# A change to a kernel

A Trainium2 kernel in Tile. Each change is traced through the code before it is run; then its result is given, and at the end why.

## The inputs

From the reference program:

~~~python
D_MODEL = 1024
BATCH = 1
SEQ = 1024
DEPTH = 1
N_HEADS = 8
N_KV_HEADS = 2
HEAD_DIM = 64
ATTN_WIDTH = N_HEADS * HEAD_DIM
KV_WIDTH = N_KV_HEADS * HEAD_DIM
WINDOW = 128
ATTN_BLOCK = 128
CONV_CH = 512
CONV_WIDTH = 31
Q_END = ATTN_WIDTH
K_END = Q_END + KV_WIDTH
V_END = K_END + KV_WIDTH
CONV_END = V_END + 2 * CONV_CH
IN_WIDTH = CONV_END + 2 * D_MODEL
N_EXPERTS = 32
TOP_K = 4
D_EXPERT = D_MODEL
SWIGLU_ALPHA = 1.702
SWIGLU_LIMIT = 7.0
MOE_BLOCK = 128
LN_EPS = 1e-5
DEEPNORM_ALPHA = (2 * DEPTH) ** 0.25
DEEPNORM_BETA = (8 * DEPTH) ** -0.25
kernel_name = "hybrid_swa_sink_conformer_moe_deepnorm"
_drawn_inputs = setup_inputs
def setup_inputs(seed: int = 0) -> dict:
    key = jax.random.key(seed)
    ks = jax.random.split(key, 24)
    def nrm(k, shape, scale):
        return jax.random.normal(k, shape, jnp.float32) * scale
    x = nrm(ks[0], (BATCH, SEQ, D_MODEL), 1.0)
    col_scale = jnp.ones((IN_WIDTH,), jnp.float32).at[K_END:V_END].set(DEEPNORM_BETA)
    w_in = nrm(ks[1], (DEPTH, D_MODEL, IN_WIDTH), D_MODEL ** -0.5) * col_scale
    b_in = nrm(ks[2], (DEPTH, IN_WIDTH), 0.02)
    attn_sinks = nrm(ks[3], (DEPTH, N_HEADS), 0.5)
    w_attn_br = nrm(ks[4], (DEPTH, ATTN_WIDTH, D_MODEL), ATTN_WIDTH ** -0.5 * DEEPNORM_BETA)
    conv_w = nrm(ks[5], (DEPTH, CONV_WIDTH, CONV_CH), CONV_WIDTH ** -0.5)
    conv_b = nrm(ks[6], (DEPTH, CONV_CH), 0.02)
    conv_ln_g = 1.0 + nrm(ks[7], (DEPTH, CONV_CH), 0.02)
    conv_ln_b = nrm(ks[8], (DEPTH, CONV_CH), 0.02)
    w_conv_br = nrm(ks[9], (DEPTH, CONV_CH, D_MODEL), CONV_CH ** -0.5 * DEEPNORM_BETA)
    b_conv_br = nrm(ks[10], (DEPTH, D_MODEL), 0.02)
    w_o = nrm(ks[11], (DEPTH, D_MODEL, D_MODEL), D_MODEL ** -0.5 * DEEPNORM_BETA)
    ln1_g = 1.0 + nrm(ks[12], (DEPTH, D_MODEL), 0.02)
    ln1_b = nrm(ks[13], (DEPTH, D_MODEL), 0.02)
    w_router = nrm(ks[14], (DEPTH, D_MODEL, N_EXPERTS), D_MODEL ** -0.5)
    b_router = nrm(ks[15], (DEPTH, N_EXPERTS), 0.01)
    w_up = nrm(ks[16], (DEPTH, N_EXPERTS, D_MODEL, 2 * D_EXPERT), D_MODEL ** -0.5)
    b_up = nrm(ks[17], (DEPTH, N_EXPERTS, 2 * D_EXPERT), 0.02)
    w_down = nrm(ks[18], (DEPTH, N_EXPERTS, D_EXPERT, D_MODEL), D_EXPERT ** -0.5 * DEEPNORM_BETA)
    b_down = nrm(ks[19], (DEPTH, N_EXPERTS, D_MODEL), 0.02)
    ln2_g = 1.0 + nrm(ks[20], (DEPTH, D_MODEL), 0.02)
    ln2_b = nrm(ks[21], (DEPTH, D_MODEL), 0.02)
    return {"x": x, "w_in": w_in, "b_in": b_in, "attn_sinks": attn_sinks, "w_attn_br": w_attn_br,
            "conv_w": conv_w, "conv_b": conv_b, "conv_ln_g": conv_ln_g, "conv_ln_b": conv_ln_b,
            "w_conv_br": w_conv_br, "b_conv_br": b_conv_br, "w_o": w_o, "ln1_g": ln1_g, "ln1_b": ln1_b,
            "w_router": w_router, "b_router": b_router, "w_up": w_up, "b_up": b_up,
            "w_down": w_down, "b_down": b_down, "ln2_g": ln2_g, "ln2_b": ln2_b}
def setup_inputs(seed=0):
    import zlib
    import numpy as np
    out = dict(_drawn_inputs(seed))
    spreads = {}
    factors = {'b_in': 5.049,
     'attn_sinks': 8.0,
     'conv_b': 5.464,
     'conv_ln_g': 7.29,
     'conv_ln_b': 8.0,
     'b_conv_br': 3.73,
     'b_router': 4.316,
     'b_up': 8.0,
     'b_down': 6.532,
     'ln2_g': 2.951,
     'ln2_b': 2.749}
    for name, (base, spread) in spreads.items():
        noise = np.random.default_rng([zlib.crc32(name.encode()), seed]).standard_normal(out[name].shape)
        drawn = base * np.exp(spread * noise) if base else spread * noise
        out[name] = jnp.asarray(drawn.astype(out[name].dtype))
    for name, factor in factors.items():
        out[name] = (out[name] * factor).astype(out[name].dtype)
    return out
~~~

## The kernel

This version passes the check below. Parts that the changes do not touch are left out, as marked.

~~~python
import math
from contextlib import ExitStack
import concourse.bass as bass
import concourse.tile as tile
from concourse import mybir
from concourse.masks import make_identity
from concourse._compat import with_exitstack
F32 = mybir.dt.float32
F32R = mybir.dt.float32r
BF16 = mybir.dt.bfloat16
I32 = mybir.dt.int32
U32 = mybir.dt.uint32
# ... lines 13 to 15 left out
PSUM = bass.MemoryType.PSUM
DRAM = bass.MemoryType.DRAM
P = 128
S = 1024
D = 1024
NB = 8
KC = 8
NE = 32
TOPK = 4
# ... lines 25 to 32 left out
SIGC = float(1.0 / (1.0 + math.exp(-SWA * LIM)))
NPX = 64
NSL = 24
COLS = 6
LNK = 0
SPL = (1, 0)
FIRST = 3
NORD = 7
MID = 16
T_AT, RT, LOG, SEL = (18, 22), 2, 6, 9
TQ = 9
TA, TB, TC, TD, TE = 0, 2, 3, 7, 2
AHEAD = 6
BROW, BC, ACTB, XG = 2, 3, 3, 3
V_AT, S_AT = (2, 3, 4, 5, 7), (0, 3)
CAPS = [320, 288, 256, 256, 256, 256, 192, 192, 192, 160, 160, 160, 160, 128, 128, 128,
        128, 128, 128, 96, 96, 96, 96, 96, 96, 64, 64, 64, 64, 64, 64, 64]
# ... lines 50 to 55 stand in the diff
                              ln1_b, w_router, b_router, w_up, b_up, w_down, b_down, ln2_g, ln2_b, out):
    nc = tc.nc
    x, w_in, b_in = x[0], w_in[0], b_in
    w_attn_br, w_conv_br, w_o = w_attn_br[0], w_conv_br[0], w_o[0]
    conv_w, w_router = conv_w[0], w_router[0]
    w_up, b_up, w_down, b_down = w_up[0], b_up[0], w_down[0], b_down[0]
    out = out[0]
    const = ctx.enter_context(tc.tile_pool(name="const", bufs=1))
    dram = ctx.enter_context(tc.tile_pool(name="dram", bufs=1, space=DRAM))
    ident = const.tile([P, P], F32, name="ident")
    make_identity(nc, ident)
    eps_t = const.tile([P, 1], F32, name="eps_t")
    nc.vector.memset(eps_t, EPS)
    hd = dram.tile([S + P, D], F32, name="hd")
    yd = dram.tile([S + P, D], F32, name="yd")
    bud = {w: dram.tile([NE, 2 * D], F32, name=f"bud{w}") for w in (P, 32)}
    xti = dram.tile([P, 2], I32, name="xti")
    tab = dram.tile([NE * TR, 2], F32, name="tab")
    def split(hi, lo, src):
        nc.scalar.activation(hi, src, AF.Copy)
        nc.vector.tensor_tensor(lo, src, hi.bitcast(F32), op=ALU.subtract)
# ... lines 77 to 80 left out
    def acc(name):
        return ps.tile([P, 512], F32, name=name, tag="acc", bufs=5)
    def trp(name):
        return ps.tile([P, 512], F32, name=name, tag="tr", bufs=3)
    class Expert:
        def __init__(self, pfx, cap, ev, idx, fast=True):
            self.pfx, self.cap, self.ev = pfx, cap, ev
            self.m, self.gi, self.si = idx
            full, rest = divmod(cap, P)
            self.blocks = [(P, i * P) for i in range(full)]
            c = full * P
            for w in (64, 32):
                if rest & w:
                    self.blocks.append((w, c))
                    c += w
            self.nb = len(self.blocks)
            self.split = fast and full > 0
            self.keep = any(w < P for w, c in self.blocks)
            self.raw, self.held, self.hi, self.lo, self.bias = {}, {}, {}, {}, {}
            self.xg, self.x = {}, {}
# ... lines 101 to 104 left out
        def t(self, tag, name, shape, dt=F32, bufs=2):
            return mo.tile(list(shape), dt, name=f"{self.pfx}{name}", tag=tag, bufs=bufs)
        def fetch(self, row=None):
            if row is None:
                row = self.ev(nc.gpsimd) * TR
            for i, (w, c) in enumerate(self.blocks):
                for g in range(P // w):
                    nc.gpsimd.dma_start(self.m[g * w:(g + 1) * w, i, :], tab[bass.ds(row + c, w), :])
        def indices(self):
            r = slice(0, self.nb)
            nc.vector.tensor_copy(self.gi[:, r], self.m[:, r, 0])
            for i, (w, c) in enumerate(self.blocks):
                if w < P:
                    nc.vector.tensor_scalar(self.si[:, i:i + 1], self.m[:, i, 0:1], float(P // w),
                                            (g32 if w == 32 else g64), op0=ALU.mult, op1=ALU.add)
        def gather(self, i):
            w = self.blocks[i][0]
            xg = self.xg[i] = self.t("xg", f"xg{i}", [P, D], bufs=XG)
            nc.gpsimd.indirect_dma_start(out=xg[:w, :], out_offset=None, in_=hd[:, :],
                                         in_offset=bass.IndirectOffsetOnAxis(ap=self.gi[:w, i:i + 1], axis=0))
        def x_T(self, i):
            w = self.blocks[i][0]
            if w == P and self.split:
                self.x[i] = tuple(self.t(f"x{a}{w}", f"x{a}{i}", [P, KC, w], F32R) for a in "hl")
            else:
                self.x[i] = (self.t(f"xh{w}", f"xr{i}", [P, KC, w]),)
            n = 4 if w == P else 8
            for k0 in range(0, KC, n):
                t = trp(f"{self.pfx}xt{i}{k0}")
                for k in range(n):
                    nc.tensor.transpose(t[:, k * w:(k + 1) * w], self.xg[i][:w, (k0 + k) * P:(k0 + k + 1) * P],
                                        ident[:w, :w])
                tv = t[:, :n * w].rearrange("p (k t) -> p k t", k=n)
                if len(self.x[i]) == 2:
                    split(self.x[i][0][:, k0:k0 + n, :], self.x[i][1][:, k0:k0 + n, :], tv)
                else:
                    nc.scalar.activation(self.x[i][0][:, k0:k0 + n, :], tv, AF.Copy)
        def load(self, s):
            ev = self.ev()
            self.raw[s], self.held[s] = [], []
            for h in range(2):
                raw = self.wslot(s, f"w{s}{h}")
                if s < 8:
                    v, k = s // 4, 2 * (s % 4) + h
                    src = w_up[bass.ds(ev, 1), k * P:(k + 1) * P, v * S:(v + 1) * S]
                else:
                    src = w_down[bass.ds(ev, 1), (s - 8) * 256:(s - 7) * 256, :].rearrange(
                        "e (p j) n -> p (e j) n", j=2)[:, h, :]
                nc.sync.dma_start(raw, src)
                self.raw[s].append(raw)
        def wslot(self, s, name, dt=F32):
# ... lines 156 to 159 left out
            self.held[s].append(i)
            return mo.tile([P, D], dt, name=f"{self.pfx}{name}", tag=f"W{i}", bufs=1)
        def split_w(self, s, h):
            if self.split:
# ... lines 164 to 166 left out
                if not self.keep:
                    wraw.add(self.held[s][0])
                    wfree.append(self.held[s].pop(0))
                self.hi.setdefault(s, []).append(hi)
                self.lo.setdefault(s, []).append(lo)
        def load_row(self, u):
            if any(w == P for w, c in self.blocks):
                row = self.brow[u] = self.t("brow", f"br{u}", [1, 512], bufs=BROW)
                nc.gpsimd.dma_start(row, bud[P][bass.ds(self.ev(nc.gpsimd), 1), u * 512:(u + 1) * 512])
        def load_bias(self, v):
            for i, (w, c) in enumerate(self.blocks):
                if w < P:
                    ng = P // w
                    bg = self.bias[v, i] = self.t(f"bg{w}", f"bg{i}{v}", [P, 8 * w])
                    src = bud[P if w == 64 else 32][bass.ds(self.ev(nc.gpsimd), 1), v * S:(v + 1) * S].rearrange(
                        "e (g n) -> e g n", g=ng)
                    for g in range(ng):
                        nc.gpsimd.dma_start(bg[g * w:(g + 1) * w], src[:, g].to_broadcast([w, 8 * w]))
        def bias_of(self, u):
            if u in self.brow:
                bc = self.t("bc", f"bc{u}", [P, 512], bufs=BC)
                nc.gpsimd.partition_broadcast(bc, self.brow.pop(u))
                for i, (w, c) in enumerate(self.blocks):
                    if w == P:
                        self.bias[u // 2, i, u % 2] = bc
        def mm(self, s, before=None):
            if s < 8 and s % 4 == 0 or s == 8:
                self.acc = [[acc(f"{self.pfx}{'d' if s == 8 else 'u'}{s}{i}{h}") for h in range(2 if w == P else 1)]
                            for i, (w, c) in enumerate(self.blocks)]
            raw, hi, lo = self.raw.pop(s), self.hi.pop(s, None), self.lo.pop(s, None)
            for i, (w, c) in enumerate(self.blocks):
                if before:
                    before(i)
                lhs = self.x[i] if s < 8 else self.aT[i]
                ng = P // w
                for kk in range(2):
                    k = 2 * (s % 4) + kk if s < 8 else 2 * (s - 8) + kk
                    st, sp = k == 0, k == KC - 1
                    if w == P and self.split:
                        terms = [(lhs[0], hi[kk]), (lhs[0], lo[kk]), (lhs[1], hi[kk])]
                    else:
                        terms = [(lhs[0], raw[kk])]
                    if w == P:
                        for h in range(2):
                            for j, (a, b) in enumerate(terms):
                                nc.tensor.matmul(self.acc[i][h], a[:, k, :], b[:, h * 512:(h + 1) * 512],
                                                 start=st and j == 0, stop=sp and j == len(terms) - 1)
                    else:
                        for j, (a, b) in enumerate(terms):
                            for g in range(ng):
                                if s < 8 and w == 32:
                                    rhs = b.rearrange("p (a f b t) -> p a b f t", a=2, b=2, t=2)[:, g // 2, g % 2]
                                else:
                                    rhs = b[:, g * 8 * w:(g + 1) * 8 * w]
                                nc.tensor.matmul(self.acc[i][0][g * w:(g + 1) * w, :8 * w], a[:, k, :], rhs,
                                                 start=st and j == 0, stop=sp and j == len(terms) - 1)
            wfree.extend(self.held.pop(s))
        def swiglu(self, v, i, h=0):
            w = self.blocks[i][0]
# ... lines 226 to 229 left out
            nc.vector.tensor_tensor(tt, self.acc[i][h][:, :n], self.bias[(v, i, h) if w == P else (v, i)], op=ALU.add)
            sg = self.t("sg", f"sg{v}{i}{h}", [P, n // 2])
            nc.scalar.activation(sg, tt[:, 0::2], AF.Sigmoid, scale=SWA)
            ln = tt[:, 1::2]
            nc.vector.tensor_scalar(ln, ln, 1.0 - LIM, 1.0 + LIM, op0=ALU.max, op1=ALU.min)
            nc.vector.scalar_tensor_tensor(ln, tt[:, 0::2], LIM, ln, op0=ALU.min, op1=ALU.mult)
            nc.vector.scalar_tensor_tensor(self.act[v, i][:, h * 256:h * 256 + n // 2], sg, SIGC, ln, op0=ALU.min,
                                           op1=ALU.mult)
        def swiglus(self, v):
            for i, (w, c) in enumerate(self.blocks):
                for h in range(2 if w == P else 1):
                    self.swiglu(v, i, h)
        def act_T(self, v, i):
            w = self.blocks[i][0]
            if v == 0:
                if w == P and self.split:
                    self.aT[i] = tuple(self.t(f"a{a}{w}", f"a{a}{i}", [P, KC, w], F32R) for a in "hl")
                else:
                    self.aT[i] = (self.t(f"ah{w}", f"ar{i}", [P, KC, w]),)
            t = trp(f"{self.pfx}aT{i}{v}")
            nq = w // 32
            k0 = 4 * v
            av = self.act[v, i].rearrange("p (g f j) -> p g j f", f=P, j=min(w // 32, 2))
            for q in range(nq):
                nc.tensor.transpose(t[:, q * P:(q + 1) * P], av[:, q // 2, q % 2, :] if w == P else av[:, 0, q, :],
                                    ident)
            if w == 64:
                tv = t[:, :2 * P].rearrange("p (j g t) -> p g j t", j=2, g=2)
                dst = [a[:, k0:k0 + 4, :].rearrange("p (g j) t -> p g j t", g=2) for a in self.aT[i]]
            else:
                tv = t[:, :nq * P].rearrange("p (k t) -> p k t", t=w)
                dst = [a[:, k0:k0 + 4, :] for a in self.aT[i]]
            if len(dst) == 2:
                split(dst[0], dst[1], tv)
            else:
                nc.scalar.activation(dst[0], tv, AF.Copy)
        def scale_out(self, i):
            w = self.blocks[i][0]
            n = D * w // P
            ys = self.ys[i] = self.t(f"ys{w}", f"ys{i}", [P, n])
            for h, a in enumerate(self.acc[i]):
                m = min(n, 512)
                nc.scalar.activation(ys[:, h * m:(h + 1) * m], a[:, :m], AF.Copy, scale=self.m[:, i, 1:2])
        def scatter(self):
            for i, (w, c) in enumerate(self.blocks):
                nc.gpsimd.indirect_dma_start(out=yd.rearrange("t (c d) -> (t c) d", c=P // w),
                                             out_offset=bass.IndirectOffsetOnAxis(
                                                 ap=(self.gi if w == P else self.si)[:, i:i + 1], axis=0),
                                             in_=self.ys.pop(i), in_offset=None, compute_op=ALU.add)
    with ExitStack() as dctx:
        dn = dctx.enter_context(tc.tile_pool(name="dn", bufs=1))
        wctx = ExitStack()
        wp = wctx.enter_context(tc.tile_pool(name="wp", bufs=2))
# ... lines 283 to 287 left out
            return ps.tile([P, 512], F32, name=name, tag="mm", bufs=3)
# ... lines 289 to 293 left out
        class Unit:
            def __init__(self, name, srcs, nk, y, post):
                self.name, self.srcs, self.nk, self.y, self.post_of = name, srcs, nk, y, post
            def load(self):
                self.raw = wp.tile([P, self.nk, P], F32, name="wraw" + self.name, tag="wraw", bufs=2)
                for dst, src in self.srcs:
                    nc.sync.dma_start(self.raw[dst], src)
# ... lines 301 to 304 left out
            def mm(self, h, hooks={}):
                t = mmps(f"{self.name}_{h}")
                yh, yl = self.y()
                for k in range(self.nk):
                    if k in hooks:
                        hooks[k]()
                    mm3(t, self.wh[:, k, :], self.wl[:, k, :], yh[k][:, halves[h]], yl[k][:, halves[h]], k == 0,
                        k == self.nk - 1)
                self.o = getattr(self, "o", []) + [t]
# ... lines 314 to 325 left out
        QM = dn.tile([P, KC, S], F32, name="qkv", tag="QM")
# ... lines 327 to 352 left out
        A, SG = [], {}
# ... lines 354 to 364 left out
        GT, M, GB = {}, [], {}
# ... lines 366 to 371 left out
        def post_ya(c):
            def post(h, sl, t):
                if not M:
                    M.append(dn.tile([P, KC, S], F32, name="merged", tag="QM"))
# ... lines 376 to 453 left out
        it = slot("C2", "it", shape=(96, tq, 2))
# ... lines 455 to 506 left out
        C = []
# ... lines 508 to 533 left out
        def scores(b, cs=(0, 2)):
            k0, W = keys(b)
# ... lines 536 to 553 left out
        def softmax(b):
            k0, W = keys(b)
# ... lines 556 to 563 left out
            for j in range(8):
                nc.scalar.activation(sc[j][:, :W], sc[j][:, :W], AF.Exp, bias=nm[:, j:j + 1],
                                     accum_out=dsum[:, j:j + 1])
            DS[b] = es, dsum
        def normalise(b):
            k0, W = keys(b)
# ... lines 570 to 681 left out
        todo = {30: [lambda: taps(8)], 31: [ln_sums], 32: [ln_center, ln_squares], 33: [ln_sumsq], 34: [ln_rstd],
# ... lines 683 to 725 left out
        M = M[0]
        wctx.close()
        wp = dctx.enter_context(tc.tile_pool(name="wp2", bufs=2, reuse_waits="tile"))
        rt = ctx.enter_context(tc.tile_pool(name="rt", bufs=1, side="right", reuse_waits="tile"))
        LG = []
        for i, ap in enumerate((ln1_g, ln1_b)):
            row = slot(f"C{i}", f"lrow{i}", shape=(1, D))
            nc.sync.dma_start(row, ap)
            bc = slot(f"A{i}", f"lbc{i}")
# ... lines 735 to 747 left out
        before = rt.tile([P, P], BF16, name="before")
        nc.gpsimd.memset(before, 1.0)
        nc.gpsimd.affine_select(before, before, pattern=[[1, P]], compare_op=ALU.is_gt, fill=0.0, base=0,
                                channel_multiplier=-1)
# ... lines 752 to 754 left out
               rt.tile([P, NE, 4], I32, name="si"))
# ... lines 756 to 770 left out
        nc.gpsimd.tensor_scalar(ida, ident, ALPHA, None, op0=ALU.mult)
# ... lines 772 to 783 left out
        MS, ST, RG, WO, YB, DST = {}, {}, {}, {}, {}, {}
# ... lines 785 to 798 left out
                ST[b] = wp.tile([P, 2, 6], F32, name=f"st{b}", tag="st")
            WO[b, h] = t
        def wo_post(b, h):
            sl = halves[h]
            nc.vector.scalar_tensor_tensor(HB[b][:, sl], HB[b][:, sl], ALPHA, WO[b, h], op0=ALU.mult, op1=ALU.add)
            nc.vector.bn_stats(ST[b][:, h, :], HB[b][:, sl])
        def ln1(b, mid=None):
            hb = HB[b]
            mv = wp.tile([P, 2], F32, name=f"mv{b}", tag="mv")
            nc.vector.bn_aggr(mv, ST[b])
            rstd = wp.tile([P, 1], F32, name=f"rstd{b}", tag="rstd")
            nc.scalar.activation(rstd, mv[:, 1:2], AF.Sqrt, bias=eps_t)
            if mid:
                mid()
            nc.vector.reciprocal(rstd, rstd)
            for sl in halves:
                nc.vector.scalar_tensor_tensor(hb[:, sl], hb[:, sl], mv[:, 0:1], LG[0][:, sl], op0=ALU.subtract, op1=ALU.mult)
                nc.vector.scalar_tensor_tensor(hb[:, sl], hb[:, sl], rstd, LG[1][:, sl], op0=ALU.mult, op1=ALU.add)
# ... lines 817 to 820 left out
        def route_T(b, is_=range(2)):
# ... lines 822 to 824 left out
            for i in is_:
                t = ps.tile([P, 512], F32, name=f"hTp{b}{i}", tag="s", bufs=2)
                for k in range(4):
                    nc.tensor.transpose(t[:, k * P:(k + 1) * P], HB[b][:, (4 * i + k) * P:(4 * i + k + 1) * P], ident)
                nc.scalar.activation(hT[:, 4 * i:4 * i + 4, :], t.rearrange("p (k t) -> p k t", k=4), AF.Copy)
        def route(b):
            hT = HT.pop(b)
            t = ps.tile([P, 512], F32, name=f"lgp{b}", tag="o", bufs=1)
            for k in range(KC):
                g = slice(k % 4 * NE, (k % 4 + 1) * NE)
# ... lines 835 to 838 left out
        def select(b):
            t, part = LGP.pop(b)
# ... lines 841 to 844 left out
            ng, ex, es = sm(b, "ng", [1]), sm(b, "ex", [TOPK]), sm(b, "esum", [1])
            nc.vector.max(top, lgt)
            nc.vector.tensor_scalar(ng, top[:, 0:1], -1.0, None, op0=ALU.mult)
            nc.scalar.activation(ex, top[:, :TOPK], AF.Exp, bias=ng, accum_out=es)
# ... lines 849 to 851 left out
            nc.vector.tensor_tensor(e4, iota0[:, None, :].to_broadcast([P, TOPK, NE]),
                                    tif[:, :, None].to_broadcast([P, TOPK, NE]), op=ALU.is_equal)
            nc.vector.tensor_reduce(mk, e4.rearrange("p k e -> p e k"), axis=AX.X, op=ALU.add)
# ... lines 855 to 857 left out
            else:
                (nc.vector if b < NB - 1 else nc.gpsimd).tensor_tensor(CM[:, b + 1, :], CM[:, b, :], mk, op=ALU.add)
            RG[b] = (e4, ex, es, tif)
        def rank(b):
            e4, ex, es, tif = RG[b]
# ... lines 863 to 866 left out
            nc.vector.reciprocal(es, es)
            nc.vector.tensor_scalar(REC[:, b, :, 1], ex, es, None, op0=ALU.mult)
            e4r, rk, dst = sm(b, "e4r", [TOPK, NE]), sm(b, "rk", [TOPK]), sm(b, "dst", [TOPK], I32)
            nc.vector.tensor_tensor(e4r, e4, t[:, None, :NE].to_broadcast([P, TOPK, NE]), op=ALU.mult)
            nc.vector.tensor_reduce(rk, e4r, axis=AX.X, op=ALU.add)
            nc.vector.scalar_tensor_tensor(dst, tif, float(TR), rk, op0=ALU.mult, op1=ALU.add)
            RG[b], DST[b] = e4, dst
        def place(b):
            for k in range(TOPK):
                nc.gpsimd.indirect_dma_start(out=tab[:, :], out_offset=bass.IndirectOffsetOnAxis(
                    ap=DST[b][:, k:k + 1], axis=0), in_=REC[:, b, k, :], in_offset=None)
        def weigh(b):
            e4 = RG[b]
            e4g, rg = sm(b, "e4g", [TOPK, NE]), sm(b, "rg", [3, NE], F32R)
            nc.vector.tensor_tensor(e4g, e4, REC[:, b, :, 1][:, :, None].to_broadcast([P, TOPK, NE]), op=ALU.mult)
            gt = sm(b, "gt", [NE])
            nc.vector.tensor_reduce(gt, e4g.rearrange("p k e -> p e k"), axis=AX.X, op=ALU.add)
            eng = nc.gpsimd if b < NB - 2 else nc.vector
            eng.tensor_copy(rg[:, 0:2, :], gt[:, None, :].to_broadcast([P, 2, NE]))
            eng.tensor_tensor(rg[:, 2, :], gt, rg[:, 0, :].bitcast(F32), op=ALU.subtract)
            RG[b] = rg
        def ranks_T(b):
            n = 3 * NE
            t = ps.tile([P, 512], F32, name=f"rgp{b}", tag="o", bufs=1)
            nc.tensor.transpose(t[:n, :P], RG[b].rearrange("p g e -> p (g e)").bitcast(F32), ident)
            nc.scalar.activation(RGT[:n, b, :], t[:n, :P], AF.Copy)
# ... lines 893 to 895 left out
        def y_init(b):
            yi = slot("O3" if b == NB - 1 else f"O{4 + b % 2}", f"yi{b}")
            for h, sl in enumerate(halves):
                nc.vector.scalar_tensor_tensor(yi[:, sl], HB[b][:, sl], ALPHA, YB[b, h], op0=ALU.mult, op1=ALU.add)
            (nc.sync if b < NB - 3 else nc.scalar).dma_start(yd[b * P:(b + 1) * P, :], yi)
        def y_ps(b, tag):
            for h, sl in enumerate(halves):
# ... lines 903 to 905 left out
        def y_out(b):
            yi = slot(f"O{4 + b % 2}", f"yi{b}")
            for h, sl in enumerate(halves):
                nc.scalar.activation(yi[:, sl], YB[b, h], AF.Copy)
            nc.scalar.dma_start(yd[b * P:(b + 1) * P, :], yi)
# ... lines 911 to 917 left out
        def order():
            t = OR["t"]
            krow, kcol, cmp = small("krow", [NE, NE]), small("kcol", [NE, 1]), small("cmp", [NE, NE])
            nc.vector.scalar_tensor_tensor(krow, t[:NE, 0:NE], float(NE), rev[:NE], op0=ALU.mult, op1=ALU.add)
            nc.vector.scalar_tensor_tensor(kcol, t[:NE, NE:NE + 1], float(NE), rcol, op0=ALU.mult, op1=ALU.add)
            nc.vector.tensor_scalar(cmp, krow, kcol, None, op0=ALU.is_gt)
            erank = OR["rank"] = small("erank", [NE, 1])
            nc.vector.tensor_reduce(erank, cmp, axis=AX.X, op=ALU.add)
# ... lines 926 to 928 left out
        nc.gpsimd.tensor_scalar(rcol, prt[:NE], -1.0, float(NE - 1), op0=ALU.mult, op1=ALU.add)
        bcol = small("bcol", [NE, 2, P])
        nc.gpsimd.tensor_copy(bcol[:, 1, :], prt[:NE].to_broadcast([NE, P]))
        gated = [0]
        def expert_of(j):
            ev = {}
            def value(eng=None):
                key = gated[0], eng
                if key not in ev:
                    src = (ids, ids2)[gated[0]]
                    ev[key] = (eng or nc.sync).value_load(src[0:1, j:j + 1], min_val=0, max_val=NE - 1)
                return ev[key]
            return Expert(f"p{j}", CAPS[j], value, [t[:, j] for t in IDX])
        ex = [expert_of(j) for pair in PAIRS for j in pair]
        wo_load(2)
        wo_split(0)
        for b in range(NB):
            last = b == NB - 1
            if 1 <= b < NB - 2:
                wo_load(b + 2)
            wo_mm(b, 0, dict(zip(T_AT, (lambda: route_T(b - 1, (0,)), lambda: route_T(b - 1, (1,))))) if b else {})
            wo_post(b, 0)
            if b == 1:
                nc.scalar.activation(bd[:3 * NE], bdr[:3 * NE], AF.Copy)
                nc.gpsimd.tensor_tensor(bd[NE:2 * NE], bdr[NE:2 * NE], bd[NE:2 * NE].bitcast(F32), op=ALU.subtract)
            if not last:
                wo_split(b + 1)
            sel = {RT: lambda: ranks_T(b - 2) if b > 1 else None, LOG: lambda: route(b - 1), SEL: lambda: select(b - 1)} if b else {}
            if not last:
# ... lines 958 to 969 left out
        b = NB - 1
# ... lines 971 to 982 left out
        nc.scalar.activation(ids, t[0:1, 64:64 + NE], AF.Copy)
# ... lines 984 to 992 left out
        weigh(b)
        ranks_T(b)
        y_mm(b, 0)
        y_mm(b, 1)
        y_init(b)
        for e in ex[:2]:
            e.fetch()
            e.indices()
        t = ps.tile([P, 512], F32, name="ccol_ps", tag="o", bufs=1)
        ccol = small("ccol", [NE, 1])
        nc.tensor.matmul(t[:NE, 0:1], CM[:, NB, :], onesb[:, 0:1], start=True, stop=True)
        nc.vector.tensor_copy(ccol, t[:NE, 0:1])
    mctx = ExitStack()
    mo = mctx.enter_context(tc.tile_pool(name="mo", bufs=2, reuse_waits="tile"))
    ps = ctx.enter_context(tc.tile_pool(name="mps", bufs=2, space=PSUM, reuse_waits="tile"))
    wfree, wraw = list(range(NSL)), set()
# ... lines 1009 to 1015 stand in the diff
        nsplit = 0
        def fits(g):
            free, q, nl = len(wfree) - 2, nsplit, nloaded + 1
            if free < 0:
                return False
            for t in range(g + 1, total):
                while t >= 0 and q < min(2 * t + AHEAD, 2 * total):
                    if q // 2 >= nl:
                        return free >= 2
                    e = G[q // 2][0]
                    if e.split:
                        free -= 2
                        if free < 0:
                            return False
                        free += not e.keep
                    q += 1
                if t >= 0:
                    e = G[t][0]
                    free += (6 if e.keep else 4) if e.split else 2
            return True
        def split_ahead(g, n=AHEAD):
            nonlocal nsplit
            while nsplit < min(2 * g + n, 2 * total):
                t = nsplit // 2
                G[t][0].split_w(G[t][1], nsplit % 2)
                nsplit += 1
        def load_ahead(g):
            nonlocal nloaded
            while nloaded < total and fits(g):
                G[nloaded][0].load(G[nloaded][1])
                nloaded += 1
        def overflow():
            t = trp("scnt_ps")
# ... lines 1049 to 1051 left out
            nc.vector.tensor_tensor(over, t[:, 0:NE], capr, op=ALU.subtract)
# ... lines 1053 to 1055 left out
            for m in range(1, S // P):
                nc.vector.scalar_tensor_tensor(nx, over, float(m * P), nx, op0=ALU.is_gt, op1=ALU.add)
# ... lines 1058 to 1060 left out
                nc.vector.tensor_tensor(cum2[:, d:], cum[:, d:], cum[:, :NE - d], op=ALU.add)
                cum, cum2 = cum2, cum
            nc.vector.tensor_copy(nxi, cum[0:1, NE - 1:NE])
            xcol = small("xcol", [P, 3])
            nc.vector.tensor_scalar(cum2, cum, prt, None, op0=ALU.is_le)
            nc.vector.tensor_reduce(xcol[:, 1:2], cum2, axis=AX.X, op=ALU.add)
            nc.vector.tensor_tensor(cum, cum, nx, op=ALU.subtract)
            nc.vector.scalar_tensor_tensor(cum, cum, -float(P), capr, op0=ALU.mult, op1=ALU.add)
            nc.vector.tensor_scalar(nx, iota0, xcol[:, 1:2], None, op0=ALU.is_equal)
            nc.vector.tensor_tensor(idr, idr, nx, op=ALU.mult)
            nc.vector.tensor_reduce(xcol[:, 0:1], idr, axis=AX.X, op=ALU.add)
            nc.vector.tensor_tensor(cum, cum, nx, op=ALU.mult)
            nc.vector.tensor_reduce(xcol[:, 2:3], cum, axis=AX.X, op=ALU.add)
            nc.vector.scalar_tensor_tensor(xcol[:, 2:3], prt, float(P), xcol[:, 2:3], op0=ALU.mult, op1=ALU.add)
            nc.vector.scalar_tensor_tensor(xcol[:, 1:2], xcol[:, 0:1], float(TR), xcol[:, 2:3], op0=ALU.mult, op1=ALU.add)
            nc.vector.tensor_scalar(xcol[:, 1:2], xcol[:, 1:2], float(NE * TR - P), None, op0=ALU.min)
# ... lines 1077 to 1092 stand in the diff
            for v in range(2):
                q = pos[e.pfx, 4 * v]
                at(q - 4, e.load_bias, v)
                at(q - 4, e.load_row, 2 * v)
                at(q - 3, e.load_row, 2 * v + 1)
                at(q, e.bias_of, 2 * v)
                at(q + 1, e.bias_of, 2 * v + 1)
                at(q + 3, e.swiglus, v)
# ... lines 1101 to 1108 stand in the diff
                at(max(tpos[n - XG], f - 12), e.gather, i)
        for n, (e, i) in enumerate(blocks):
            if e is not ex[0]:
                at(tpos[n], e.x_T, i)
        def behind(g):
            for f, a in sorted(todo.pop(g, ()), key=lambda fa: rank_of.index(fa[0].__name__)):
                f(*a)
        for g in range(FIRST):
            G[g][0].load(G[g][1])
            nloaded += 1
        for e, i in blocks[:XG]:
            e.gather(i)
        nc.gpsimd.tensor_copy(ids2, ids)
        gated[0] = 1
        load_ahead(-3)
        split_ahead(0, 1)
        e = ex[0]
        e.x_T(0)
        split_ahead(-1)
        for g in sorted(g for g in todo if g < 0):
            behind(g)
        nc.vector.tensor_copy(bcol[:, 0, :], ccol[0:NE].to_broadcast([NE, P]))
        for g, (e, s) in enumerate(G):
            split_ahead(g)
            e.mm(s, (lambda i: e.x_T(i) if i else None) if g == 0 else None)
            if g == 200:
# ... lines 1135 to 1196 stand in the diff
_OUTS = [((1, S, D), 'float32')]
def kernel(**inputs):
    import numpy as _np
    import concourse.bacc as _bacc
    import concourse.tile as _tile
    from concourse import mybir as _mybir
    from concourse.bass_utils import run_bass_kernel_spmd as _run
    nc = _bacc.Bacc("TRN2", target_bir_lowering=False, num_devices=1)
    arrays, args = {}, []
    for name in _INS:
        a = _np.ascontiguousarray(inputs[name])
        arrays[f"in_{name}_dram"] = a
        args.append(nc.dram_tensor(f"in_{name}_dram", a.shape, _mybir.dt.from_np(a.dtype), kind="ExternalInput").ap())
    for i, (shape, dtype) in enumerate(_OUTS):
        dt = _mybir.dt.from_np(_np.dtype(dtype))
        args.append(nc.dram_tensor(f"out_{i}_dram", shape, dt, kind="ExternalOutput").ap())
# ... lines 1213 to 1216 left out
~~~

## The check

Each version is built for the chip and then run in the instruction-level simulator with its race detector on. The run must end, and the outputs must be finite and agree with the reference within bounds. A version can fail by a data race, a semaphore race, a deadlock, NaN or inf, wrong values, a read of memory that it has not written, or a refusal by the build. The simulator fills memory that was never written with NaN and refuses most reads of bytes that still belong to an earlier tile. Tile gives a tile its slot at its first write; tiles of one tag take their slots in the order in which the code first writes them, while other ready work may be reordered; a deadlock over slots is found when the kernel is built. The race detector takes semaphore waits and drains, with what follows from them, as order. Queue order serves between TensorE's matmuls and transposes, except in the row-tile case below; on another engine it does not order a compute instruction's write after an earlier compute instruction's read, whatever the distance. It also counts as data races, when nothing orders them, two engines on one PSUM bank and 32-partition quadrant, reads included; two matmuls from different row tiles of one tiling mode into one bank and quadrant; and two Pool instructions in which different Q7 cores both read or both write the same 16 partitions, the cores being counted from each operand's start partition. A wait on an engine's compute instruction covers its earlier compute instructions. Most reads of SBUF or PSUM bytes last written under another tensor's name are refused, padding included.

## Change 1, to the kernel above

~~~diff
--- before.py
+++ after.py
@@ -50,6 +50,7 @@
 PAIRS = [(6, 31), (1, 30), (13, 19), (2, 29), (9, 14), (7, 20), (21, 22), (0, 28), (15, 23), (3, 27), (10, 16), (8, 24),
          (11, 17), (4, 26), (12, 18), (5, 25)]
 TR = 9 * P
+FDVE = (0, 4)
 @with_exitstack
 def kernel_body(ctx: ExitStack, tc: tile.TileContext, x, w_in, b_in, attn_sinks, w_attn_br,
                               conv_w, conv_b, conv_ln_g, conv_ln_b, w_conv_br, b_conv_br, w_o, ln1_g,
@@ -1009,7 +1010,8 @@
     with tc.manual_schedule():
         NS = 12
         pairs = [(ex[n], ex[n + 1]) for n in range(0, NE, 2)]
-        G = [(e, 4 * ph + s) for pair in pairs for ph in range(3) for e in pair for s in range(4)]
+        G = [(e, 4 * ph + s) for pair in pairs[:-1] for ph in range(3) for e in pair for s in range(4)]
+        G += [(e, s) for e in pairs[-1] for s in range(NS)]
         total = len(G)
         pos = {(e.pfx, s): g for g, (e, s) in enumerate(G)}
         nloaded = 0
@@ -1077,16 +1079,90 @@
             xci = small("xci", [P, 2], I32)
             nc.vector.tensor_copy(xci, xcol[:, 0:2])
             nc.sync.dma_start(xti[:, :], xci)
+        last = ex[-1]
+        assert [w for w, c in last.blocks] == [64]
+        FY, F = {}, {}
+        HALVES = (slice(0, 512), slice(512, 1024))
+        in_halves = lambda ap: ap.rearrange("t (c d) -> (t c) d", c=2)
+        def fin_const():
+            for i, ap in enumerate((ln2_g, ln2_b)):
+                t = F["w", i] = mo.tile([P, D], F32, name=f"l2w{i}", tag="xg", bufs=XG)
+                nc.gpsimd.dma_start(t, ap.to_broadcast([P, D]))
+            for i, ap in enumerate((ln2_g, ln2_b)):
+                t = F["h", i] = mo.tile([P, 512], F32, name=f"l2h{i}", tag="bc", bufs=BC)
+                for h, sl in enumerate(HALVES):
+                    nc.gpsimd.dma_start(t[h * 64:(h + 1) * 64], ap[:, sl].to_broadcast([64, 512]))
+            av, df = (mo.tile([P, P], F32, name=n, tag=n, bufs=1) for n in ("f_av", "f_df"))
+            for h in range(2):
+                nc.vector.tensor_tensor(av[:, h * 64:(h + 1) * 64], ident[:, 0:64], ident[:, 64:128], op=ALU.add)
+            nc.vector.tensor_scalar(av, av, 0.5, None, op0=ALU.mult)
+            nc.vector.tensor_tensor(df, ident, av, op=ALU.subtract)
+            F["av"], F["df"] = av, df
+            F["s"] = mo.tile([P, 4, NB], F32, name="f_s", tag="f_s", bufs=1)
+        def fin_gather():
+            F["y"] = mo.tile([P, 512], F32, name="yg", tag="ys64", bufs=2)
+            nc.gpsimd.indirect_dma_start(out=F["y"], out_offset=None, in_=in_halves(yd),
+                                         in_offset=bass.IndirectOffsetOnAxis(ap=last.si[:, 0:1], axis=0))
+        def fin_load(b, tag, pfx="fy"):
+            FY[b] = mo.tile([P, D], F32, name=f"{pfx}{b}", tag=tag, bufs=1 if tag[0] == "W" else 2)
+            nc.gpsimd.dma_start(FY[b], yd[b * P:(b + 1) * P, :])
+        def fin_stats(b, dve=False):
+            y, s = FY[b], F["s"][:, :, b:b + 1]
+            if dve:
+                st = mo.tile([P, 2, 6], F32, name=f"fst{b}", tag="fst")
+                for h, sl in enumerate(HALVES):
+                    nc.vector.bn_stats(st[:, h, :], y[:, sl])
+                mv = mo.tile([P, 2], F32, name=f"fmv{b}", tag="fmv")
+                nc.vector.bn_aggr(mv, st)
+                nc.vector.tensor_scalar(s[:, 1], mv[:, 0:1], -1.0, None, op0=ALU.mult)
+                nc.vector.tensor_scalar(s[:, 2], mv[:, 1:2], float(D), None, op0=ALU.mult)
+            else:
+                for i, f in enumerate((AF.Copy, AF.Square)):
+                    o = mo.tile([P, D], F32, name=f"fo{b}{i}", tag="ys128")
+                    if i == 0:
+                        nc.scalar.activation(o, y, AF.Copy, accum_out=s[:, 0])
+                        nc.scalar.activation(s[:, 1], s[:, 0], AF.Copy, scale=-1.0 / D)
+                    else:
+                        nc.scalar.activation(o, y, AF.Square, bias=s[:, 1], accum_out=s[:, 2])
+            nc.vector.scalar_tensor_tensor(y, y, s[:, 1], F["w", 0], op0=ALU.add, op1=ALU.mult)
+        def fin_out(*bs):
+            s = F["s"][:, :, bs[0]:bs[-1] + 1]
+            nc.scalar.activation(s[:, 3], s[:, 2], AF.Sqrt, bias=eps_t, scale=1.0 / D)
+            nc.vector.reciprocal(s[:, 3], s[:, 3])
+            for b in bs:
+                y = FY.pop(b)
+                nc.vector.scalar_tensor_tensor(y, y, F["s"][:, 3, b:b + 1], F["w", 1], op0=ALU.mult, op1=ALU.add)
+                nc.sync.dma_start(out[b * P:(b + 1) * P, :], y)
+        def fin_slots():
+            y = F["y"]
+            nc.vector.scalar_tensor_tensor(y, last.acc[0][0], last.m[:, 0, 1:2], y, op0=ALU.mult, op1=ALU.add)
+            st = mo.tile([P, 6], F32, name="fsts", tag="fst")
+            nc.vector.bn_stats(st, y)
+            mv = mo.tile([P, 2], F32, name="fmvs", tag="fmv")
+            nc.vector.bn_aggr(mv, st)
+            t = trp("fsp")
+            nc.tensor.matmul(t[:, 0:2], F["av"], mv, start=True, stop=True)
+            nc.tensor.matmul(t[:, 2:3], F["df"], mv[:, 0:1], start=True, stop=True)
+            s = mo.tile([P, 4], F32, name="fss", tag="fss", bufs=1)
+            nc.vector.tensor_copy(s[:, 0:3], t[:, 0:3])
+            nc.vector.scalar_tensor_tensor(s[:, 3:4], s[:, 2:3], s[:, 2:3], s[:, 1:2], op0=ALU.mult, op1=ALU.add)
+            nc.scalar.activation(s[:, 3:4], s[:, 3:4], AF.Sqrt, bias=eps_t)
+            nc.vector.scalar_tensor_tensor(y, y, s[:, 0:1], F["h", 0], op0=ALU.subtract, op1=ALU.mult)
+            nc.vector.reciprocal(s[:, 3:4], s[:, 3:4])
+            nc.vector.scalar_tensor_tensor(y, y, s[:, 3:4], F["h", 1], op0=ALU.mult, op1=ALU.add)
+        def fin_scatter():
+            nc.gpsimd.indirect_dma_start(out=in_halves(out), out_offset=bass.IndirectOffsetOnAxis(
+                ap=last.si[:, 0:1], axis=0), in_=F["y"], in_offset=None, bounds_check=2 * S - 1, oob_is_err=False)
         todo = {}
         rank_of = ("x_T", "swiglus", "act_T", "scale_out", "bias_of", "scatter", "fetch", "indices", "gather", "load_row",
-                   "load_bias")
+                   "load_bias", "fin_const", "fin_gather", "fin_load", "fin_stats", "fin_out")
         def at(g, f, *a):
             todo.setdefault(g, []).append((f, a))
         blocks = [(e, i) for e in ex for i in range(e.nb)]
         g0 = {e.pfx: pos[e.pfx, 0] for e in ex}
         tpos = [g0[e.pfx] - 2 - e.nb + i for e, i in blocks]
         for n, e in enumerate(ex):
-            p = g0[e.pfx] - 4 * (n % 2)
+            p = g0[e.pfx] // 24 * 24
             if n > 1:
                 at(p - 16, e.fetch)
                 at(p - 13, e.indices)
@@ -1101,8 +1177,19 @@
             for i in range(e.nb):
                 at(pos[e.pfx, 4 + i], e.act_T, 0, i)
                 at(pos[e.pfx, 8 + (i > 0)], e.act_T, 1, i)
-                at(pos[e.pfx, 11], e.scale_out, i)
-            at(pos[e.pfx, 11] + 2, e.scatter)
+                if e is not last:
+                    at(pos[e.pfx, 11], e.scale_out, i)
+            if e is not last:
+                at(pos[e.pfx, 11] + (0 if e is ex[-2] else 2), e.scatter)
+        q = pos[last.pfx, 0]
+        at(q - 3, fin_const)
+        at(q, fin_gather)
+        for b in range(NB):
+            at(q, fin_load, b, ("xh128", "xl128", "ah128", "al128")[b // 2])
+        for s, b in zip((4, 5, 6, 7, 8, 9, 10, 11), range(NB)):
+            at(q + s, fin_stats, b, b in FDVE)
+        for s, bs in ((7, (0, 1)), (8, (2, 3)), (9, (4, 5)), (11, (6, 7))):
+            at(q + s, fin_out, *bs)
         for n, (e, i) in enumerate(blocks):
             if n >= XG:
                 f = g0[e.pfx] // 24 * 24
@@ -1135,62 +1222,40 @@
                 overflow()
             load_ahead(g)
             behind(g)
-        for g in sorted(todo):
-            behind(g)
+        assert not todo
+        fin_slots()
+        fin_scatter()
+        last.scale_out(0)
     nxv = nc.values_load(nxi[0:1, 0:1], min_val=0, max_val=NPX)
-    with tc.For_i(0, nxv, 1) as it:
-        xe = mo.tile([1, 2], I32, name="xe", tag="xe")
-        nc.sync.dma_start(xe, xti[bass.ds(it, 1), :])
-        ev = {n: n.value_load(xe[0:1, 0:1], min_val=0, max_val=NE - 1) for n in (nc.sync, nc.gpsimd)}
-        row = nc.gpsimd.value_load(xe[0:1, 1:2], min_val=0, max_val=NE * TR - P)
-        idx = [mo.tile([P, 4, 2], F32, name="xm", tag="xm"), mo.tile([P, 4], I32, name="xgi", tag="xgi"), None]
-        e = Expert("x", P, lambda eng=nc.sync: ev[eng], idx, fast=False)
-        e.fetch(row)
-        e.indices()
-        e.gather(0)
-        e.x_T(0)
-        for s in range(12):
-            e.load(s)
-            e.mm(s)
-            if s in (3, 7):
-                for u in (s // 2 - 1, s // 2):
-                    e.load_row(u)
-                    e.bias_of(u)
-                e.swiglus(s // 4)
-                e.act_T(s // 4, 0)
-        e.scale_out(0)
-        e.scatter()
+    with tc.If(nxv > 0):
+        last.scatter()
+        with tc.For_i(0, nxv, 1) as it:
+            xe = mo.tile([1, 2], I32, name="xe", tag="xe")
+            nc.sync.dma_start(xe, xti[bass.ds(it, 1), :])
+            ev = {n: n.value_load(xe[0:1, 0:1], min_val=0, max_val=NE - 1) for n in (nc.sync, nc.gpsimd)}
+            row = nc.gpsimd.value_load(xe[0:1, 1:2], min_val=0, max_val=NE * TR - P)
+            idx = [mo.tile([P, 4, 2], F32, name="xm", tag="xm"), mo.tile([P, 4], I32, name="xgi", tag="xgi"), None]
+            e = Expert("x", P, lambda eng=nc.sync: ev[eng], idx, fast=False)
+            e.fetch(row)
+            e.indices()
+            e.gather(0)
+            e.x_T(0)
+            for s in range(12):
+                e.load(s)
+                e.mm(s)
+                if s in (3, 7):
+                    for u in (s // 2 - 1, s // 2):
+                        e.load_row(u)
+                        e.bias_of(u)
+                    e.swiglus(s // 4)
+                    e.act_T(s // 4, 0)
+            e.scale_out(0)
+            e.scatter()
+        for b in range(NB):
+            fin_load(b, f"W{b}", "ry")
+            fin_stats(b, True)
+            fin_out(b)
     mctx.close()
-    fin = ctx.enter_context(tc.tile_pool(name="fin", bufs=2, reuse_waits="tile"))
-    FY, LG2 = [], []
-    for b in range(NB):
-        FY.append(fin.tile([P, D], F32, name=f"fy{b}", tag="fy", bufs=8))
-        nc.sync.dma_start(FY[b], yd[b * P:(b + 1) * P, :])
-        if b < 2:
-            row = fin.tile([1, D], F32, name=f"l2row{b}", tag=f"l2row{b}", bufs=1)
-            nc.scalar.dma_start(row, (ln2_g, ln2_b)[b])
-            bc = fin.tile([P, D], F32, name=f"l2bc{b}", tag=f"l2bc{b}", bufs=1)
-            nc.gpsimd.partition_broadcast(bc, row)
-            LG2.append(bc)
-    for b in range(NB):
-        y = FY[b]
-        mv = fin.tile([P, 2], F32, name=f"fmv{b}", tag="fmv")
-        st = fin.tile([P, 2, 6], F32, name=f"fst{b}", tag="fst")
-        for h in range(2):
-            nc.vector.bn_stats(st[:, h, :], y[:, h * 512:(h + 1) * 512])
-        nc.vector.bn_aggr(mv, st)
-        rstd = fin.tile([P, 1], F32, name=f"frs{b}", tag="frs")
-        nc.scalar.activation(rstd, mv[:, 1:2], AF.Sqrt, bias=eps_t)
-        nc.vector.reciprocal(rstd, rstd)
-        for c in range(2) if b >= NB - 2 else (None,):
-            cs = slice(None) if c is None else slice(c * 512, (c + 1) * 512)
-            nc.vector.scalar_tensor_tensor(y[:, cs], y[:, cs], mv[:, 0:1], LG2[0][:, cs], op0=ALU.subtract, op1=ALU.mult)
-            if b == NB - 1 or c == 1:
-                nc.vector.scalar_tensor_tensor(y[:, cs], y[:, cs], rstd, LG2[1][:, cs], op0=ALU.mult, op1=ALU.add)
-            else:
-                nc.scalar.activation(y[:, cs], y[:, cs], AF.Copy, scale=rstd)
-                nc.gpsimd.tensor_tensor(y[:, cs], y[:, cs], LG2[1][:, cs], op=ALU.add)
-            (nc.scalar if b % 2 else nc.sync).dma_start(out[b * P:(b + 1) * P, cs], y[:, cs])
 _INS = ['x', 'w_in', 'b_in', 'attn_sinks', 'w_attn_br', 'conv_w', 'conv_b', 'conv_ln_g', 'conv_ln_b', 'w_conv_br',
         'b_conv_br', 'w_o', 'ln1_g', 'ln1_b', 'w_router', 'b_router', 'w_up', 'b_up', 'w_down', 'b_down', 'ln2_g',
         'ln2_b']
~~~

### Trace

1. Hunks in order.
 - `FDVE = (0, 4)`: picks which row blocks take their statistics on VectorE.
 - `G`: the last pair runs expert by expert instead of phase by phase.
 - New `fin_*` functions: tags `xg`, `bc`, `f_av`, `f_df`, `f_s`, `ys64`, `xh128`/`xl128`/`ah128`/`al128`, `ys128`, `fst`, `fmv`, `fss`, `W0`..`W7`, and one `tr` bank.
 - `rank_of` gains five names, and `p` becomes `g0 // 24 * 24`.
 - The last expert loses its scheduled `scale_out` and `scatter`. The other expert of its pair scatters at +0.
 - `assert not todo`, then `fin_slots`, `fin_scatter` and `last.scale_out(0)`.
 - The overflow loop moves inside `tc.If(nxv > 0)` with a full redo of the final norm. The old `fin` pool goes.

2. Schedule numbers. There are 32 experts of 12 steps, so `total` = 384. The last pair is (5, 25). `CAPS[5]` = 256 gives two 128 blocks and `CAPS[25]` = 64 gives one, so the assert `[64]` holds. Expert 5 has g 360..371, expert 25 has 372..383, and q = 372. In earlier pairs the odd expert has g0 = base + 4, and `g0 // 24 * 24` equals the old `g0 - 4`. For expert 25, p = 360: fetch at 344, indices at 347, gather at max(tpos of expert 18 = 337, 348) = 348, x_T at 369. The order is right.

3. Does `assert not todo` hold? The largest keys are q + 11 = 383 for `fin_stats`/`fin_out`, 371 for expert 5's scatter, and 359 + 2 = 361 for expert 18's scatter. Negative keys are consumed before the loop. Every `__name__` is in `rank_of`. It holds.

4. Data flow inside the last pair. Expert 5: `mm` s = 4 at 364 allocates four `acc` banks after `swiglus(0)` at 363 has read the old four. s = 8 at 368 follows `swiglus(1)` at 367. `act_T(0)` runs at 364/365 and `act_T(1)` at 368/369, while k = 4 is first read at s = 10, g = 370. Expert 25: swiglus at 375 and 379, act_T at 376 and 380, with k = 4 read at 382. `acc` with 5 banks never needs a bank whose release comes later in order. `fits` and `split_ahead` walk `G` generically. Pair (12, 18) already has 24 split steps in a row, so twelve are no heavier. No slot cycle shows.

5. `xg` slots (3). The gathers at 348 hold all three. x_T releases two at 356 and 357, and the third at 369, where `x_T` ranks ahead of `fin_const`. `F["w",0]` and `F["w",1]` take two and stay live into the redo. Can the loop still gather? Its body allocates one `xg`, and one slot is left.

6. `bc` slots (3). Expert 5's four `bc` tiles are last read at 367. `F["h"]` takes two at 369. The loop needs two at once, but `F["h"]` is last read in `fin_slots`, before the If, so they are free. Expert 25 has no `brow`, so its `bias_of` allocates nothing.

7. `FY` slots. b // 2 maps eight tiles onto four tags of two. [P, D] fp32 is 4 KiB, equal to [P, 8, 128]. Expert 5 reads x last at 367 and aT last in `mm` at 371, and the loads are written at 372. Expert 25 uses `xh64` and `ah64`. The `ys128` scratch starts at 377, after the scatter at 371. `ys64` holds `F["y"]` and expert 25's `ys`, exactly two. The `W0`..`W7` tiles of the redo have the weight-tile size and follow the loop's last reads. No tag blocks.

8. Is `yd` complete before it is read? Behind g = 371, `scale_out` ranks before `scatter`. `fin_gather` and `fin_load` come at 372. The Trainium skill says queue placement does not order a DMA read after an earlier DMA write; a completion wait does. `yd` is a tile of the `dram` pool, so the framework emits that wait from its access history, as it does for the chained accumulating scatters.

9. Statistics. On ScalarE: s0 = sum, s1 = -sum/D, s2 = sum of (y - mean)². On VectorE: s1 = -mean, s2 = var·D. `fin_out` takes sqrt(s2/D + eps), then the reciprocal. `(y + s1) * g`, then `* rstd + b`, is the norm. The stats of blocks 0..7 run at 376..383; outputs (0,1) at 379, (2,3) at 380, (4,5) at 381, (6,7) at 383, and `fin_stats` ranks before `fin_out`. Each statistic precedes its use. Blocks 0 and 4 never write s0, and nothing reads their s0.

10. The correction rows. `si` = 2·token + half, the same index as the old scatter. Partitions 0..63 hold columns 0..511 and 64..127 the rest, matching `acc` rows g·64 with `rhs = b[:, g * 8 * w...]`. y = acc · weight + gathered half row. `av` has 0.5 at both members of a pair, so its product is the mean of means and the mean of variances. `df` = I - `av` gives m_h - mean, which is ± the same value, so its square plus the average variance is the full variance. Both matrices are symmetric, so the transposed stationary operand is harmless. The gain halves in `F["h"]` match. This is exact layer norm.

11. Legality. The first `scalar_tensor_tensor` has one PSUM input; `m` and `y` are in SBUF. `bn_stats` sees 512 columns. The two start=True matmuls share a bank in disjoint columns, and the second clears only status bits, which the skill's PSUM page says leaves data intact. The 3-column copy reads only written columns. `bn_aggr` on a [P, 6] tile is one record; the earlier calls used [P, 2, 6]. `ln2_g` is [1, D], since the old code copied it to a [1, D] row, so the broadcast sources are well formed.

12. Padding slots. Their indices reach 2304 halves of `yd`, and the gather reads those rows. A NaN there would not be harmless, since 0·NaN is NaN. Who writes rows 1024..1151? The initialising line is left out. The old accumulating scatter already reads and adds to its destination at padding indices, but that does not show who wrote those rows. On output `bounds_check=2 * S - 1` with `oob_is_err=False` drops indices from 2048 up, and `out` viewed in halves has 2048 rows.

13. Double writes of `out`. `fin_out` writes all rows from the sync queue, then `fin_scatter` rewrites rows from the Pool queue. Is that ordered? The skill gives no order between DMAs, so a tracked write-after-write is needed. The framework's hook records such dependencies by access, but `out` is an external tensor, not a pool tile. Whether its accesses are tracked is not fixed by the printed lines. If tracked, the scatter waits for the eight stores, and the redo's stores wait for the scatter. This is the main exposure.

14. The If branch. `last.scatter()` uses `ys` written by `last.scale_out(0)` outside. It adds the missing contribution before the loop's additions, and the redo reads `yd` afterwards; all three go through tracked `yd`. `e.scatter` in the loop uses `ys128`. With nxv = 0 the corrected rows stand. With nxv > 0 everything is recomputed. Both paths are right.

15. Space. The new persistent tags are two 512-byte tiles, one of 128 bytes and small statistics, about 1.3 KiB per partition with padding. The old `fin` pool did not coexist with `mo`. The total cannot be formed from the printed lines.

16. Weighing. Slots, schedule and algebra all close. What remains: tracking of the two writes to `out` (a possible data race), padding rows of `yd`, and the small growth of `mo`. The riskiest new access is `fin_scatter` over rows just stored by `fin_out`; write-after-write tracking closes it if it covers `out`. The forecast is a pass.

Verdict before the run: it passes the check (chance of passing: 75 in 100).

### Result

The version passed the check. It also gave the right result on a Trainium2 chip.

## Why change 1 passed

A near version read memory that it had not written, or went out of bounds:

~~~text
RuntimeError: Attempt to read data for sbuf tensor gi_3628 (id: 338) accessed memory that's uninitialized
~~~

From that version to this one:

~~~diff
--- before.py
+++ after.py
@@ -1163,5 +1163,5 @@
         tpos = [g0[e.pfx] - 2 - e.nb + i for e, i in blocks]
         for n, e in enumerate(ex):
-            p = g0[e.pfx] - 4 * (n % 2)
+            p = g0[e.pfx] // 24 * 24
             if n > 1:
                 at(p - 16, e.fetch)
~~~

The most fragile place is the start of the last expert, which the new `G += [(e, s) for e in pairs[-1] for s in range(NS)]` moves from offset 4 of its 24-step pair to offset 12. Its `g0` is 372. The gather does not follow `g0`: it uses `f = g0[e.pfx] // 24 * 24` = 360 in `at(max(tpos[n - XG], f - 12), e.gather, i)`, which gives max(337, 348) = 348.

With `p = g0[e.pfx] // 24 * 24` = 360, fetch falls at 344 and indices at 347, one step before the gather.

The near version kept `p = g0[e.pfx] - 4 * (n % 2)`. For n = 31 that is 368, so fetch falls at 352 and indices at 355, seven steps after the gather. `gather` takes its offsets from `self.gi[:w, i:i + 1]`, and only `indices` writes them. The message names exactly such a read, of `gi_3628`. It does not name the expert, but the two versions differ only in `p`, and only this expert has an odd n and an offset other than 4, so it is the only one whose hooks the repair moves.

In all other pairs both formulas agree. The deciding rule comes from the code and the message: under the manual schedule a gather must be written after the conversion that fills its index tile.

The trace in hindsight. The forecast was right. Step 2 decided it: fetch 344, indices 347, gather 348, all correct on recount, as is tpos 337 for expert 18. It did not say that the old formula would have put indices at 355. 

Step 16 named `fin_scatter` as the riskiest new access, while the near run failed at the index read. Step 13 left tracking of `out` open, and step 12 left the `yd` padding rows open, with the initialising line left out. Step 15 could not form the space total. The pass settles all three for the checker: no race on `out` and no unwritten read of `yd` on the paths that ran, and enough space. The chip run gave the right result, though one run does not prove the order of the two writes to `out`.

To carry over. When a schedule change moves where an expert starts, recompute every hook position for it, and check that the hook filling the index tile comes before the gather, especially where the two use different base formulas.
